# A change to a kernel

A Trainium2 kernel in raw Bass. Each change is traced through the code before it is run; then its result is given, and at the end why.

## The inputs

From the reference program:

~~~python
D_MODEL = 1024
BATCH = 1
SEQ = 256
DEPTH = 2
CHUNK = 64
Q_BLOCK = 128
NORM_EPS = 1e-6
D_RNN = D_MODEL
LRU_BLOCKS = 16
LRU_BLOCK_DIM = D_RNN // LRU_BLOCKS
CONV_WIDTH = 4
LRU_C = 8.0
DIFF_HEADS = 8
DIFF_HEAD_DIM = D_MODEL // DIFF_HEADS // 2
DIFF_WIDTH = DIFF_HEADS * 2 * DIFF_HEAD_DIM
SWA_Q_HEADS = 16
SWA_KV_HEADS = 2
SWA_HEAD_DIM = 64
SWA_GROUP = SWA_Q_HEADS // SWA_KV_HEADS
WINDOW = 128
WINDOW_CHUNKS = WINDOW // CHUNK
REL_BUCKETS = 32
REL_MAX_DISTANCE = 1024
N_ATTN_HEADS = DIFF_HEADS + SWA_Q_HEADS
N_BRANCHES = 3
PEER_HEADS = 8
PEER_N_KEYS = 128
PEER_N_EXPERTS = PEER_N_KEYS * PEER_N_KEYS
PEER_TOPK = 16
PEER_D_KEY = 256
PEER_HALF = PEER_D_KEY // 2
PEER_BLOCK = 128
SPLITS = (D_RNN, D_RNN, DIFF_WIDTH, DIFF_WIDTH, DIFF_WIDTH,
          SWA_Q_HEADS * SWA_HEAD_DIM, SWA_KV_HEADS * SWA_HEAD_DIM, SWA_KV_HEADS * SWA_HEAD_DIM)
D_IN_PROJ = sum(SPLITS)
kernel_name = "hybrid_lru_diffattn_swa_peer_block"
~~~

The reference program's inputs, by name, type and shape:

~~~text
x: float32 [1, 256, 1024]
rel_bias: float32 [32, 24]
final_norm_g: float32 [1024]
norm_mix_g: float32 [2, 1024]
w_in: float32 [2, 1024, 6400]
conv_w: float32 [2, 4, 1024]
conv_b: float32 [2, 1024]
lru_wx: float32 [2, 16, 64, 64]
lru_bx: float32 [2, 16, 64]
lru_wa: float32 [2, 16, 64, 64]
lru_ba: float32 [2, 16, 64]
lru_a_param: float32 [2, 1024]
diff_lambda: float32 [2, 4, 64]
diff_subln_g: float32 [2, 128]
swa_sinks: float32 [2, 16]
w_gate: float32 [2, 1024, 3072]
b_gate: float32 [2, 3072]
w_branch: float32 [2, 3, 1024, 1024]
w_out: float32 [2, 1024, 1024]
norm_ffn_g: float32 [2, 1024]
peer_wq: float32 [2, 1024, 2048]
peer_subkeys: float32 [2, 8, 2, 128, 128]
peer_u: float32 [2, 16384, 1024]
peer_v: float32 [2, 16384, 1024]
~~~

## The kernel

This version passes the check below. Parts that the changes do not touch are left out, as marked.

~~~python
import concourse.bass as bass
from concourse import mybir
from contextlib import ExitStack
import numpy as np
F32 = mybir.dt.float32
F32R = mybir.dt.float32r
U32 = mybir.dt.uint32
I32 = mybir.dt.int32
ALU = mybir.AluOpType
ACT = mybir.ActivationFunctionType
AX = mybir.AxisListType.X
P = 128
DEPTH = 2
SEQ = 256
D = 1024
DC = D // P
TT = SEQ // P
HEADS_DIFF = 8
# ... lines 19 to 29 left out
N_IN = 50
N_GATE = 24
N_BRANCH = 24
# ... lines 33 to 36 left out
T_LRUX, T_LRUG, T_DQ, T_DK, T_DV, T_SQ, T_SK, T_SV = 0, 8, 16, 24, 32, 40, 48, 49
# ... lines 38 to 40 left out
V_MIXG, V_CONVW, V_CONVB, V_BX, V_BA, V_APAR, V_BGATE, V_FFNG, V_SUBLN, N_VEC = 0, 8, 40, 48, 56, 64, 72, 96, 104, 105
# ... lines 42 to 52 left out
class Chain:
    def __init__(self, eng, sem, drains=False):
        self.eng, self.sem, self.drains = eng, sem, drains
# ... lines 56 to 66 left out
    def enter(self, turn, per):
        self.base, self.turn, self.per, self.n = self.base + self.n, turn, per, 0
    def leave(self, turns):
        assert self.n == self.per, (self.n, self.per)
        self.base, self.turn, self.n = self.base + turns * self.per, None, 0
def blocks_loop(eng, first, count, body):
    fours = count // 4
    if fours:
        with eng.Fori(0, fours) as n:
            for i in range(4):
                body(n * 4 + i, n * 4 + (first + i), (first + i) % 4, n, i)
    for b in range(4 * fours, count):
        body(b, first + b, (first + b) % 4, None, b - 4 * fours)
def trunk(nc, stream, vecs, cst, rel_bias, bucket_onehot, lam_consts, final_g, diff_lambda, sinks,
          lru_w, subkeys, x_in, out):
    top = ExitStack()
    def sb(stack, name, shape, dt=F32):
        return stack.enter_context(nc.sbuf_tensor(name, shape, dt))
    with top:
        sem_list = []
        def sem(name):
            s = top.enter_context(nc.semaphore(name))
            sem_list.append(s)
            return s
        x = sb(top, "x", [P, TT, D])
        consts = sb(top, "consts", [P, N_CST])
        vec = sb(top, "vec", [P, N_VEC])
# ... lines 94 to 96 left out
        h_hi = sb(top, "h_hi", [P, DC, SEQ], F32R)
        h_lo = sb(top, "h_lo", [P, DC, SEQ], F32R)
# ... lines 99 to 103 left out
        halfpow = sb(top, "halfpow", [P, 16])
        bank = [top.enter_context(nc.psum_tensor(f"bank{i}", [P, 512], F32)) for i in range(8)]
# ... lines 106 to 111 left out
        tdram = nc.dram_tensor("rel_line", (N_BIAS, N_REL), F32, kind="Internal").ap()
        hankel = nc.dram_tensor("rel_hankel", (N_BIAS, P, SEQ), F32, kind="Internal").ap()
# ... lines 114 to 116 left out
        w_used = sem("w_used")
        up_read = sem("up_read")
# ... lines 119 to 123 left out
        xr_done = sem("xr_done")
        tp_done = sem("tp_done")
        tp_read = sem("tp_read")
        h_done = sem("h_done")
        const_in = sem("const_in")
        vec_in = sem("vec_in")
        stored = sem("stored")
        once = sem("once")
        proj_done = sem("proj_done")
# ... lines 133 to 138 stand in the diff
        staged = sem("staged")
        scored, max_done, exp_done, attn_done = sem("scored"), sem("max_done"), sem("exp_done"), sem("attn_done")
        pt_done, pt_read, pv_done, pv_read = sem("pt_done"), sem("pt_read"), sem("pv_done"), sem("pv_read")
        pad_done = sem("pad_done")
        on_sum, on_pow, on_done, ot_done, ot_read = sem("on_sum"), sem("on_pow"), sem("on_done"), sem("ot_done"), sem("ot_read")
        o_hi_done, o_parts = sem("o_hi_done"), sem("o_parts")
        mix_done = sem("mix_done")
        x_done = sem("x_done")
        q_done, sc_done, sc_read = sem("q_done"), sem("sc_done"), sem("sc_read")
# ... lines 148 to 159 left out
        with ExitStack() as part:
            onehot_sb = sb(part, "onehot_sb", [32, N_REL])
            rel_sb = sb(part, "rel_sb", [32, N_BIAS])
            line_sb = sb(part, "line_sb", [N_BIAS, N_REL])
            with nc.Block() as block:
                @block.sync
                def _(sp):
# ... lines 167 to 173 left out
                    sp.dma_start(hankel, bass.AP(tdram.tensor, 0, [[N_REL, N_BIAS], [1, P], [1, SEQ]])).then_inc(stored, 16)
# ... lines 175 to 197 left out
        def split_hi(act, blk, ring):
            slot, sub = ring // 2, ring % 2
            if sub == 0:
                act.wait_ge(raw_in[slot], blk * 4 + (16 - 4 * ring))
            for k in range(2):
                act.wait_ge(w_used, blk * 2 + (k + 1))
                act.activation(w_hi[:, (ring % 2) * 2 + k, :], raw[:, slot, sub, 512 * k:512 * k + 512], ACT.Copy).then_inc(w_hi_done, 1)
        def split_half(dve, blk, ring, k):
            slot, sub = ring // 2, ring % 2
            q = (ring % 2) * 2 + k
            dve.wait_ge(w_hi_done, blk * 2 + (k + 1))
            dve.tensor_tensor(w_lo[:, q, :], raw[:, slot, sub, 512 * k:512 * k + 512], w_hi[:, q, :].bitcast(F32), ALU.subtract).then_inc(w_parts, 1)
        def split_lo(dve, blk, ring):
            for k in range(2):
                split_half(dve, blk, ring, k)
        def up_block(pe, blk, ring, n_up, ps, rhs_hi, rhs_lo):
            pe.wait_ge(up_read, n_up + 1)
            for k in range(2):
                q = (ring % 2) * 2 + k
                pe.wait_ge(w_parts, blk * 2 + (k + 9))
                for c in range(4):
                    hi, lo = w_hi[:, q, P * c:P * c + P], w_lo[:, q, P * c:P * c + P]
                    first, last = k == 0 and c == 0, k == 1 and c == 3
                    pe.matmul(ps, hi, rhs_hi(4 * k + c), start=first, stop=False)
                    pe.matmul(ps, hi, rhs_lo(4 * k + c), start=False, stop=False)
                    ins = pe.matmul(ps, lo, rhs_hi(4 * k + c), start=False, stop=last)
                ins.then_inc(w_used, 1)
        def down_block(pe, blk, ring, k_blk, acc, first, last):
            pe.wait_ge(a_parts, k_blk + 1)
            a = ring % 2
            for k in range(2):
                q = (ring % 2) * 2 + k
                pe.wait_ge(w_parts, blk * 2 + (k + 9))
# ... lines 231 to 236 left out
                ins.then_inc(w_used, 1)
        def table_of(act, ch, func):
            ch(act.activation(warm[:], halfpow[:, 0:1], func))
        def norm_act(act, ch):
            for t in range(TT):
                ch(act.activation(xr[:, t, :], x[:, t, :], ACT.Square, accum_out=ss[:, t:t + 1]))
            act.activation(rstd[:], ss[:], ACT.Copy, scale=1.0 / D, bias=EPS).then_inc(sums_done, 1)
# ... lines 244 to 246 left out
        def norm_dve(dve, ch, g_col, h):
            dve.wait_ge(rstd_done, 1)
            for t in range(TT):
                dve.tensor_scalar(xr[:, t, :], x[:, t, :], rstd[:, t:t + 1], None, ALU.mult).then_inc(xr_done, 1)
            dve.wait_ge(vec_in, VEC_LOADS)
            for c in range(DC):
                dve.wait_ge(tp_done, c + 1)
                dve.tensor_scalar(h[:, c, :], bank[4 + c % 2][:, 0:SEQ], vec[:, g_col + c:g_col + c + 1], None, ALU.mult).then_inc(tp_read, 1)
                dve.wait_ge(tp_read, c + 1)
                ch(dve.tensor_copy(h_hi[:, c, :], h[:, c, :]))
                dve.tensor_tensor(h_lo[:, c, :], h[:, c, :], h_hi[:, c, :].bitcast(F32), ALU.subtract).then_inc(h_done, 1)
        def norm_pe(pe):
            pe.wait_ge(xr_done, TT)
            for c in range(DC):
# ... lines 261 to 265 left out
        def part_hi(act, src, k, a):
            act.activation(a_hi[:, a, :], src(k), ACT.Copy).then_inc(a_hi_done, 1)
        def part_lo(dve, src, k, a):
            dve.wait_ge(a_hi_done, k + 1)
            dve.tensor_tensor(a_lo[:, a, :], src(k), a_hi[:, a, :].bitcast(F32), ALU.subtract).then_inc(a_parts, 1)
        def add_to_x(dve, acc, halves):
            dve.wait_ge(w_used, halves)
            for t in range(TT):
                for k in range(2):
                    part = x[:, t, 512 * k:512 * k + 512]
                    dve.tensor_tensor(part, part, acc[2 * t + k][:, :], ALU.add).then_inc(x_done, 1)
            dve.wait_ge(x_done, 2 * TT)
        def one(ap):
            return ap.rearrange("p o s -> p (o s)")
        with nc.Fori(0, DEPTH) as layer:
            with ExitStack() as part:
                proj = sb(part, "proj", [P, N_IN, SEQ])
                gates = sb(part, "gates", [P, N_GATE, SEQ])
                o_hi = sb(part, "o_hi", [P, N_BRANCH, SEQ], F32R)
                o_lo = sb(part, "o_lo", [P, N_BRANCH, SEQ], F32R)
                mix = sb(part, "mix", [P, DC, SEQ])
                v_nat = sb(part, "v_nat", [P, TT, D + P])
# ... lines 288 to 293 stand in the diff
                gate_x = v_nat[:].rearrange("p a b -> p (a b)")[:, 0:DC * SEQ].rearrange("p (a b) -> p a b", a=DC)
                prob = mix[:, 0:4, :].rearrange("p (a b) s -> p a b s", a=2)
                prob_t = mix[:, 4:8, :].rearrange("p (a b) (c s) -> p a (b c) s", a=2, c=2)
                o_nat = proj[:, T_DV:T_DV + 8, :].rearrange("p (a b) (c s) -> p a (b c) s", a=TT, c=2)
# ... lines 298 to 303 stand in the diff
                oss, orstd = small[:, 28:44], small[:, 44:60]
                nsink, lam_c = small[:, 64:80], small[:, 80:82]
                B_BR, B_OUT = N_IN + N_GATE, N_IN + N_GATE + N_BRANCH
                OUTS = (T_LRUG, T_DQ, T_SQ)
                VEC_LOADS = 5 * 16
                with nc.Block() as block:
                    @block.sync
                    def _(sp):
                        sp.sem_inc(w_parts, 8)
                        sp.dma_start(vec[:], vecs[bass.ds(layer, 1)].rearrange("o p c -> (o p) c")).then_inc(vec_in, 16)
                        sp.dma_start(hank[:, 0, 0, :], spread(diff_lambda[bass.ds(layer, 1)], 0, P)).then_inc(vec_in, 16)
                        sp.dma_start(nsink, spread(sinks[bass.ds(layer, 1)], 0, P)).then_inc(vec_in, 16)
                        sp.dma_start(lam_c, spread(lam_consts[bass.ds(layer, 1)], 0, P)).then_inc(vec_in, 16)
                        sp.dma_start(lru_ws, lru_w[bass.ds(layer, 1)].rearrange("o p a b c -> (o p) a b c")).then_inc(vec_in, 16)
                        before = B_BR // 2 + 2
                        load_pairs(sp, layer, 0, 0, before)
                        sp.wait_ge(lru_done, 1)
                        for g in range(2):
                            for side in range(2):
                                sp.dma_start(skd[64 * side:64 * side + 64, g, :], proj[64 * g:64 * g + 64, T_SK, :]).then_inc(sk_turned, 16)
                        with sp.Fori(0, 4) as n:
                            for s in range(2):
                                sp.wait_ge(scored, n * 4 + (2 * s + 2))
                                sp.dma_start(hank[:, s, 0, :], hankel[bass.ds(n * 2 + s, 1)].rearrange("h p f -> (h p) f")).then_inc(hank_in[s], 16)
                        with sp.Fori(4, 8) as n:
                            for s in range(2):
                                sp.wait_ge(scored, n * 4 + (2 * s + 2))
                                sp.dma_start(hank[:, s, :, :], hankel[bass.ds(n * 4 + (2 * s - HEADS_DIFF), 2)].rearrange("h p f -> p h f")).then_inc(hank_in[s], 16)
                        load_pairs(sp, layer, 0, before, MIX_BLOCKS // 2)
                    @block.gpsimd
                    def _(pool):
                        ch = Chain(pool, s_pool, drains=True)
                        norm_pool(pool)
                        pool.wait_ge(proj_done, N_IN + N_GATE)
# ... lines 338 to 341 left out
                        def unit_in(m, s, swa, g):
# ... lines 343 to 348 left out
                            else:
                                for c in range(2):
                                    r = slice(64 * c, 64 * c + 64)
                                    ch(pool.tensor_copy(qk[r, s, c, :], one(proj[r, bass.ds(m + T_DQ, 1), :])))
                                pool.tensor_copy(qk[:, s, 2, :], one(proj[:, bass.ds(m + T_DK, 1), :])).then_inc(staged, 1)
                        with pool.Fori(0, 4) as n:
                            ch.enter(n, 4)
                            for s in range(2):
                                unit_in(n * 2 + s, s, False, 0)
                        ch.leave(4)
                        pool.wait_ge(sk_turned, 64)
                        for g in range(2):
                            with pool.Fori(4 + 2 * g, 6 + 2 * g) as n:
                                ch.enter(n - (4 + 2 * g), 4)
                                for s in range(2):
                                    unit_in(n * 2 + s, s, True, g)
                            ch.leave(2)
# ... lines 366 to 368 left out
                    def _(act):
                        ch = Chain(act, s_act)
                        act.sem_inc(exp_done, 4)
                        norm_act(act, ch)
                        split_hi(act, 0, 0)
                        def project(first, count, func, bias):
                            def body(k, blk, ring, n, i):
                                split_hi(act, blk + 1, (ring + 1) % 4)
                                act.wait_ge(w_used, blk * 2 + 6)
                                dst = one((gates if bias else proj)[:, bass.ds(blk - (N_IN if bias else 0), 1), :])
                                b = vec[:, bass.ds(k + V_BGATE, 1)] if bias else 0.0
# ... lines 380 to 409 stand in the diff
                            act.wait_ge(vt_done, i + 1)
                            if i < 4:
                                act.activation(v_nat[:, i // 2, 512 * (i % 2):512 * (i % 2) + 512], bank[6 + i % 2][:, :], ACT.Copy).then_inc(vt_read, 1)
                            else:
                                act.activation(v_nat[:, :, D:D + P], bank[6][:, 0:SEQ].rearrange("p (a b) -> p a b", a=TT), ACT.Copy).then_inc(vt_read, 1)
                        def unit(m, s, swa):
                            for t in range(TT):
                                S = bank[2 + 2 * s + t][:, :].rearrange("p (a b) -> p a b", a=2)
                                lo, hi = (64 if swa and t else 0), P * (t + 1)
                                act.wait_ge(max_done, m * 2 + (t + 1))
                                act.wait_ge(pt_done, m * 2 + (t + 1))
                                if swa:
                                    act.activation(esink[:, 2 * t:2 * t + 2], esink[:, 2 * t:2 * t + 2], ACT.Exp)
                                for c in range(2):
                                    ins = act.activation(prob[:, t, c, lo:hi], S[:, c, lo:hi], ACT.Exp, scale=SCALE,
                                                         bias=nmax[:, 2 * t + c:2 * t + c + 1], accum_out=zsum[:, 2 * t + c:2 * t + c + 1])
                                ins.then_inc(exp_done, 1)
                            for t in range(TT):
                                act.wait_ge(pt_done, m * 2 + (t + 3))
                                T = bank[6 + t][:, :].rearrange("p (a b) -> p a b", a=4)
                                pick = slice(0, 2 * t + 2 if t else 1) if not swa else (slice(0, 4) if t else slice(0, 4, 2))
                                if not swa:
                                    pick = slice(0, t + 1)
                                act.activation(prob_t[:, t, pick, :], T[:, pick, :], ACT.Copy).then_inc(pt_read, 1)
                            for t in range(TT):
                                act.wait_ge(pv_done, m * 2 + (t + 1))
                                dst = one(proj[:, bass.ds(m + (T_SQ - HEADS_DIFF), 1), P * t:P * t + P]) if swa else one(o_nat[:, t, bass.ds(m, 1), :])
                                act.activation(dst, bank[6 + t][:, 0:P], ACT.Copy).then_inc(pv_read, 1)
                        for swa in (False, True):
                            if swa:
                                act.wait_ge(pad_done, 1)
                            with act.Fori(4 * swa, 4 * swa + 4) as n:
# ... lines 442 to 444 left out
                        act.activation(o_hi[:, 16:24, :], proj[:, T_SQ:T_SQ + 8, :], ACT.Copy).then_inc(o_hi_done, 1)
                        act.wait_ge(ot_read, 4)
                        act.activation(o_hi[:, 8:16, :], proj[:, T_DQ:T_DQ + 8, :], ACT.Copy).then_inc(o_hi_done, 1)
                        blocks_loop(act, B_BR, N_BRANCH, lambda k, blk, ring, n, i: split_hi(act, blk + 1, (ring + 1) % 4))
                        src = lambda k: one(mix[:, bass.ds(k, 1), :])
                        act.wait_ge(mix_done, 1)
                        part_hi(act, src, 0, B_OUT % 2)
                        def ahead(k, blk, ring, n, i):
                            split_hi(act, blk + 1, (ring + 1) % 4)
                            part_hi(act, src, k + 1, (ring + 1) % 2)
                        blocks_loop(act, B_OUT, N_OUT - 1, ahead)
                    @block.vector
                    def _(dve):
# ... lines 458 to 523 stand in the diff
                            for t in range(TT):
                                S = bank[2 + 2 * s + t][:, :].rearrange("p (a b) -> p a b", a=2)
                                lo, hi = (64 if swa and t else 0), P * (t + 1)
                                a = slice(2 * t, 2 * t + 2)
                                dve.wait_ge(scored, m * 2 + (t + 5))
                                ch(dve.tensor_reduce(top_s[:, a], S[:, :, lo:hi], AX, ALU.max))
                                if swa:
                                    ns = small[:, bass.ds(m * 2 + (64 - HEADS_SWA), 2)]
                                    ch(dve.scalar_tensor_tensor(out=nmax[:, a], in0=top_s[:, a], scalar=-SCALE, in1=ns, op0=ALU.mult, op1=ALU.min))
                                    dve.tensor_tensor(esink[:, a], nmax[:, a], ns, ALU.subtract).then_inc(max_done, 1)
                                else:
                                    dve.tensor_scalar(nmax[:, a], top_s[:, a], -SCALE, None, ALU.mult).then_inc(max_done, 1)
                            for t in range(TT):
                                lo, hi = (64 if swa and t else 0), P * (t + 1)
                                a = slice(2 * t, 2 * t + 2)
                                z0, z1 = rz[:, 2 * t:2 * t + 1], rz[:, 2 * t + 1:2 * t + 2]
                                dve.wait_ge(exp_done, m * 2 + (t + 5))
                                if swa:
                                    ch(dve.tensor_tensor(zsum[:, a], zsum[:, a], esink[:, a], ALU.add))
                                ch(dve.reciprocal(rz[:, a], zsum[:, a]))
                                if swa:
                                    dve.tensor_scalar(prob[:, t, 0, lo:hi], prob[:, t, 0, lo:hi], z0, None, ALU.mult)
                                    dve.tensor_scalar(prob[:, t, 1, lo:hi], prob[:, t, 1, lo:hi], z1, None, ALU.mult).then_inc(attn_done, 1)
                                else:
                                    dve.tensor_scalar(z1, z1, nlam, None, ALU.mult)
                                    ch(dve.tensor_scalar(prob[:, t, 0, lo:hi], prob[:, t, 0, lo:hi], z0, None, ALU.mult))
                                    dve.scalar_tensor_tensor(out=prob[:, t, 0, lo:hi], in0=prob[:, t, 1, lo:hi], scalar=z1, in1=prob[:, t, 0, lo:hi],
                                                             op0=ALU.mult, op1=ALU.add).then_inc(attn_done, 1)
# ... lines 552 to 566 left out
                        dve.tensor_scalar(oss, oss, 1.0 / P, EPS, ALU.mult, ALU.add).then_inc(on_sum, 1)
                        dve.wait_ge(on_pow, 1)
                        on = o_nat.rearrange("p a b s -> p (a b) s")
                        dve.tensor_tensor(on, on, spread(orstd.rearrange("p (a o) -> p a o", o=1), 2, P), ALU.mult).then_inc(on_done, 1)
                        for i in range(4):
                            t, h = i // 2, 4 * (i % 2)
                            dve.wait_ge(ot_done, i + 1)
                            dve.tensor_scalar(proj[:, T_DQ + h:T_DQ + h + 4, P * t:P * t + P], bank[2 + i][:, :].rearrange("p (a b) -> p a b", a=4),
                                              vec[:, V_SUBLN:V_SUBLN + 1], lam_c[:, 1:2], ALU.mult, ALU.mult).then_inc(ot_read, 1)
                        for k, b in ((2, 2), (3, 1)):
                            dve.wait_ge(o_hi_done, k)
                            dve.wait_ge(ot_read, 4)
                            dve.tensor_tensor(o_lo[:, 8 * b:8 * b + 8, :], proj[:, OUTS[b]:OUTS[b] + 8, :], o_hi[:, 8 * b:8 * b + 8, :].bitcast(F32), ALU.subtract).then_inc(o_parts, 1)
                        ch(dve.memset(mix[:, :, :], 0.0))
                        for b in range(3):
                            with dve.Fori(0, 2) as n:
                                ch.enter(n, 8)
                                for i in range(4):
                                    m = 4 * n + i
                                    blk = 4 * n + (B_BR + 8 * b + i)
                                    ring = (B_BR + 8 * b + i) % 4
                                    split_lo(dve, blk + 1, (ring + 1) % 4)
                                    dve.wait_ge(w_used, blk * 2 + 6)
                                    ins = dve.tensor_tensor(gated[:, i % 2, :], one(gates[:, bass.ds(m + 8 * b, 1), :]), bank[ring % 2][:, 0:SEQ], ALU.mult)
                                    ch(ins)
                                    dve.sem_inc(up_read, 1)
                                    acc = one(mix[:, bass.ds(m, 1), :])
                                    ch(dve.tensor_tensor(acc, acc, gated[:, i % 2, :], ALU.add))
                            ch.leave(2)
                        dve.sem_inc(mix_done, 1)
                        src = lambda k: one(mix[:, bass.ds(k, 1), :])
                        part_lo(dve, src, 0, B_OUT % 2)
                        def ahead(k, blk, ring, n, i):
                            split_lo(dve, blk + 1, (ring + 1) % 4)
                            part_lo(dve, src, k + 1, (ring + 1) % 2)
                        blocks_loop(dve, B_OUT, N_OUT - 1, ahead)
                        add_to_x(dve, bank[2:6], 2 * MIX_BLOCKS + 4)
                    @block.tensor
                    def _(pe):
                        pe.sem_inc(w_used, 4)
                        pe.sem_inc(up_read, 2)
                        pe.sem_inc(scored, 4)
                        pe.sem_inc(pt_done, 2)
# ... lines 610 to 626 stand in the diff
                                pe.wait_ge(vt_read, i - 1)
                            for j in range(4 if i < 4 else 2):
                                src = proj[:, T_DV + 4 * (i % 2) + j, P * (i // 2):P * (i // 2) + P] if i < 4 else proj[:, T_SV, P * j:P * j + P]
# ... lines 630 to 636 stand in the diff
                            pe.wait_ge(exp_done, m * 2 + 2)
                            for t in range(TT):
                                S = bank[2 + 2 * s + t][:, :].rearrange("p (a b) -> p a b", a=2)
                                lo, hi = (64 if swa and t else 0), P * (t + 1)
                                f = P if t == 0 else 0
                                for c in range(2):
                                    pe.matmul(S[:, c, lo:hi], flip8, hank[:, s, c if swa else 0, lo + f:hi + f], start=True, stop=False)
                                    pe.matmul(S[:, c, lo:hi], qk[:, s, c, P * t:P * t + P], qk[:, s, 2, lo:hi], start=False, stop=False)
                                    if swa and t:
                                        pe.matmul(S[:, c, 64:128], row_hi, neg, start=False, stop=False)
# ... lines 647 to 700 left out
            with ExitStack() as part:
                A = sb(part, "A", [P, KEYS, SEQ])
# ... lines 703 to 728 left out
                B_U, B_V = N_WQ, N_WQ + N_U
                VEC_LOADS = 16
                with nc.Block() as block:
                    @block.sync
                    def _(sp):
                        sp.sem_inc(w_parts, 8)
                        sp.dma_start(vec[:], vecs[bass.ds(layer, 1)].rearrange("o p c -> (o p) c")).then_inc(vec_in, 16)
# ... lines 736 to 741 left out
                    def _(act):
# ... lines 743 to 745 left out
                        def read_up(dst, func):
                            def body(k, blk, ring, n, i):
                                split_hi(act, blk + 1, (ring + 1) % 4)
                                act.wait_ge(w_used, blk * 2 + 6)
                                act.activation(one(dst(k)), bank[ring % 2][:, 0:SEQ], func).then_inc(up_read, 1)
                            return body
                        blocks_loop(act, 0, N_WQ, read_up(lambda k: q_t[:, bass.ds(k, 1), :] if not isinstance(k, int) else q_t[:, k:k + 1, :], ACT.Copy))
                        for i in range(8):
                            act.wait_ge(sc_done, i + 1)
                            act.activation(score[:, 4 * i:4 * i + 4, :].rearrange("p a b -> p (a b)"), bank[2 + i % 6][:, :], ACT.Copy).then_inc(sc_read, 1)
# ... lines 756 to 759 left out
                        def stage_lists(p, s):
                            act.activation(lists[:, s, :, :], score[:, bass.ds(p * 2, 2), :], ACT.Copy).then_inc(lists_in, 1)
# ... lines 762 to 765 left out
                        def read_gelu(k, ring):
                            act.wait_ge(w_used, (k + B_U) * 2 + 6)
                            act.activation(one(A[:, bass.ds(k, 1), :]), bank[ring % 2][:, 0:SEQ], ACT.Gelu_apprx_tanh).then_inc(up_read, 1)
# ... lines 769 to 780 left out
                        for k in range(30, 36):
# ... lines 782 to 785 left out
                            if k == 35:
                                act.wait_ge(cand_done, 1)
                                act.activation(lists[:, 0, 0, 0:N_CAND], cand[:, 0, :], ACT.Copy).then_inc(cand_in, 1)
                            read_gelu(k, ring)
                        with act.Fori(0, UNITS - 1) as n:
                            for i in range(4):
                                k, ring = n * 4 + (36 + i), (B_U + 36 + i) % 4
                                split_hi(act, k + (B_U + 1), (ring + 1) % 4)
                                if i == 3:
                                    act.wait_ge(cand_top, n + 1)
                                    act.activation(one(sel_s[:, bass.ds(n, 1), :]), best[:, 0, 0, :], ACT.Copy)
                                    act.activation(lists[:, 0, 0, 0:N_CAND], one(cand[:, bass.ds(n + 1, 1), :]), ACT.Copy).then_inc(cand_in, 1)
# ... lines 798 to 801 left out
                        act.activation(sel_s[:, UNITS - 1, :], best[:, 0, 0, :], ACT.Copy).then_inc(cand_in, 1)
                        read_gelu(100, (B_U + 100) % 4)
                        act.wait_ge(soft_in, 1)
                        act.activation(sel_s, sel_s, ACT.Exp).then_inc(soft_out, 1)
# ... lines 806 to 809 left out
                        src = lambda k: one(A[:, bass.ds(k, 1), :])
# ... lines 811 to 817 left out
                    def _(dve):
# ... lines 819 to 823 left out
                        with dve.Fori(0, 8) as n:
                            dve.sem_clear(s_dve)
                            for s in range(2):
# ... lines 827 to 831 left out
                                half = lambda j: split_half(dve, n * 4 + (B_U + 1 + 2 * s + j // 2), (1 + 2 * s + j // 2) % 4, j % 2)
# ... lines 833 to 870 left out
                        with dve.Fori(0, UNITS) as n:
                            dve.sem_clear(s_dve)
                            half = lambda j: split_half(dve, n * 4 + (B_U + 37 + j // 2), (1 + j // 2) % 4, j % 2)
# ... lines 874 to 895 left out
                            dve.tensor_tensor(hit, hit, spread(cand_i[:, bass.ds(n, 1), :], 1, TOPK), ALU.mult).then_inc(s_dve, 1)
# ... lines 897 to 902 left out
                        half = lambda j: split_half(dve, B_U + 101 + j // 2, (1 + j // 2) % 4, j % 2)
# ... lines 904 to 919 left out
                        dve.tensor_tensor(picks[:, 2, :, :].rearrange("p a (h k) -> p (a h) k", h=PEER_HEADS), sel_s,
                                          spread(best_f[:].rearrange("p (u o) -> p u o", o=1), 2, TOPK), ALU.mult).then_inc(routed, 1)
# ... lines 922 to 929 left out
                        dve.wait_ge(up_read, 2 + B_V)
# ... lines 931 to 936 left out
                        def weigh(g, s):
                            dve.wait_ge(g_done, g + 1)
                            a = A[:, :, bass.ds(g * 4, 4)]
                            dve.tensor_tensor(a, a, bank[2 + s][:, :].rearrange("p (k j) -> p j k", k=4), ALU.mult).then_inc(g_read, 1)
# ... lines 941 to 949 left out
                        src = lambda k: one(A[:, bass.ds(k, 1), :])
# ... lines 951 to 957 left out
                    def _(pe):
                        pe.sem_inc(w_used, 4)
                        pe.sem_inc(up_read, 2)
                        norm_pe(pe)
                        pe.wait_ge(h_done, DC)
                        h_rhs = (lambda c: h_hi[:, c, :], lambda c: h_lo[:, c, :])
                        body = lambda k, blk, ring, n, i: up_block(pe, blk, ring, blk, bank[ring % 2][:, 0:SEQ], *h_rhs)
                        blocks_loop(pe, 0, N_WQ, body)
                        pe.wait_ge(up_read, 2 + N_WQ)
# ... lines 967 to 993 left out
        with ExitStack() as part:
            xr = sb(part, "xr", [P, TT, D])
            g_all = sb(part, "g_all", [P, D])
            with nc.Block() as block:
# ... lines 998 to 1011 left out
                def _(dve):
                    dve.wait_ge(const_in, 16)
                    dve.wait_ge(rstd_done, 1)
                    for t in range(TT):
                        dve.scalar_tensor_tensor(out=xr[:, t, :], in0=x[:, t, :], scalar=rstd[:, t:t + 1], in1=g_all[:],
                                                 op0=ALU.mult, op1=ALU.mult).then_inc(x_done, 1)
# ... lines 1018 to 1068 left out
~~~

## The check

Each version is built for the chip and then run in the instruction-level simulator with its race detector on. The run must end, and the outputs must be finite and agree with the reference within bounds. A version can fail by a data race, a semaphore race, a deadlock, NaN or inf, wrong values, a read of memory that it has not written, or a refusal by the build. The simulator fills memory that was never written with NaN and refuses most reads of bytes that still belong to an earlier tile. The race detector takes semaphore waits and drains, with what follows from them, as order. Queue order serves between TensorE's matmuls and transposes, except in the row-tile case below; on another engine it does not order a compute instruction's write after an earlier compute instruction's read, whatever the distance. It also counts as data races, when nothing orders them, two engines on one PSUM bank and 32-partition quadrant, reads included; two matmuls from different row tiles of one tiling mode into one bank and quadrant; and two Pool instructions in which different Q7 cores both read or both write the same 16 partitions, the cores being counted from each operand's start partition. A wait on an engine's compute instruction covers its earlier compute instructions. Most reads of SBUF or PSUM bytes last written under another tensor's name are refused, padding included.

## Change 1, to the kernel above

~~~diff
--- before.py
+++ after.py
@@ -133,6 +133,7 @@
         lam_sum, lam_exp, lam_done = sem("lam_sum"), sem("lam_exp"), sem("lam_done")
         conv_done, lru_mm, lru_sig = sem("conv_done"), sem("lru_mm"), sem("lru_sig")
         lru_xg, lru_exp, lru_u, lru_sqrt, lru_done = sem("lru_xg"), sem("lru_exp"), sem("lru_u"), sem("lru_sqrt"), sem("lru_done")
+        lru_out = sem("lru_out")
         vt_done, vt_read = sem("vt_done"), sem("vt_read")
         sk_turned = sem("sk_turned")
         hank_in = [sem(f"hank_in{i}") for i in range(2)]
@@ -288,6 +289,7 @@
                 hank = sb(part, "hank", [P, 2, 2, SEQ])
                 qk = sb(part, "qk", [P, 2, 3, SEQ])
                 small = sb(part, "small", [P, 96])
+                lru_st = sb(part, "lru_st", [P, 2, 2, P])
                 xr = mix[:].rearrange("p (a b) s -> p a (b s)", a=TT)
                 lru_ws = qk[:].rearrange("p a b s -> p (a b s)")[:, 0:D].rearrange("p (m i c) -> p m i c", i=2, c=64)
                 lamv = hank[:, 0, 0, :].rearrange("p (a b) -> p a b", a=4)
@@ -298,6 +300,8 @@
                 o_sq = proj[:, T_DK:T_DK + 8, :].rearrange("p (a b) (c s) -> p a (b c) s", a=TT, c=2)
                 skd = proj[:, T_LRUX:T_LRUX + 2, :]
                 gated = hank[:, 0, :, :]
+                a_sq = hank[:, 1, :, :]
+                log_a2 = small[:, 84:92]
                 top_s, nmax, zsum, rz, esink = [small[:, 4 * i:4 * i + 4] for i in range(5)]
                 nlam, lsum, lam_e = small[:, 20:21], small[:, 22:24], small[:, 24:26]
                 log_a, ls_e, ls_z, ls_p = [small[:, 28 + 8 * i:36 + 8 * i] for i in range(4)]
@@ -380,30 +384,48 @@
                                 act.activation(dst, bank[ring % 2][:, 0:SEQ], func, bias=b).then_inc(up_read, 1)
                             blocks_loop(act, first, count, body)
                         project(T_LRUX, 8, ACT.Copy, False)
+                        act.wait_ge(lam_sum, 1)
+                        act.activation(lam_e, lsum, ACT.Exp)
+                        act.activation(ls_e, ls_e, ACT.Exp).then_inc(lam_exp, 1)
                         table_of(act, ch, ACT.Gelu_apprx_tanh)
                         project(T_LRUG, 8, ACT.Gelu_apprx_tanh, False)
-                        project(T_DQ, N_IN - T_DQ, ACT.Copy, False)
+                        table_of(act, ch, ACT.Sigmoid)
+                        def read_proj(blk, ring):
+                            act.wait_ge(w_used, blk * 2 + 6)
+                            act.activation(one(proj[:, bass.ds(blk, 1), :]), bank[ring % 2][:, 0:SEQ], ACT.Copy).then_inc(up_read, 1)
+                        with act.Fori(0, 4) as n:
+                            for i in range(4):
+                                blk = n * 4 + (T_DQ + i)
+                                split_hi(act, blk + 1, (i + 1) % 4)
+                                if i % 2:
+                                    k = i // 2
+                                    m = n * 2 + k
+                                    act.wait_ge(lru_mm, m + 3)
+                                    act.activation(one(gate_x[:, bass.ds(m, 1), :]), bank[2 + k][:, 0:SEQ], ACT.Sigmoid, bias=vec[:, bass.ds(n * 2 + (V_BX + k), 1)])
+                                    act.activation(one(proj[:, bass.ds(n * 2 + (T_LRUX + k), 1), :]), bank[2 + k][:, SEQ:2 * SEQ], ACT.Sigmoid, bias=vec[:, bass.ds(n * 2 + (V_BA + k), 1)]).then_inc(lru_sig, 1)
+                                read_proj(blk, i)
+                        act.wait_ge(lam_done, 1)
+                        table_of(act, ch, ACT.Exp)
+                        with act.Fori(0, 4) as n:
+                            for i in range(4):
+                                blk = n * 4 + (T_DV + i)
+                                split_hi(act, blk + 1, (i + 1) % 4)
+                                if i % 2:
+                                    k = i // 2
+                                    m = n * 2 + k
+                                    act.wait_ge(lru_xg, m + 1)
+                                    ga = one(proj[:, bass.ds(m, 1), :])
+                                    act.activation(one(gate_x[:, bass.ds(m, 1), :]), ga, ACT.Tanh, scale=small[:, bass.ds(n * 2 + (28 + k), 1)])
+                                    act.activation(a_sq[:, k, :], ga, ACT.Exp, scale=small[:, bass.ds(n * 2 + (84 + k), 1)])
+                                    act.activation(ga, ga, ACT.Exp, scale=small[:, bass.ds(n * 2 + (28 + k), 1)]).then_inc(lru_exp, 1)
+                                read_proj(blk, i)
+                        project(48, 2, ACT.Copy, False)
+                        act.wait_ge(lru_u, DC)
+                        act.activation(gate_x, gate_x, ACT.Sqrt, scale=-1.0).then_inc(lru_sqrt, 1)
                         table_of(act, ch, ACT.Sigmoid)
                         project(N_IN, N_GATE, ACT.Sigmoid, True)
                         act.wait_ge(up_read, 2 + N_IN + N_GATE)
                         act.sem_inc(proj_done, N_IN + N_GATE)
-                        with act.Fori(0, DC // 2) as n:
-                            for s in range(2):
-                                act.wait_ge(lru_mm, n * 2 + (s + 1))
-                                act.activation(one(gate_x[:, bass.ds(n * 2 + s, 1), :]), bank[2 + s][:, 0:SEQ], ACT.Sigmoid, bias=vec[:, bass.ds(n * 2 + (V_BX + s), 1)])
-                                act.activation(one(proj[:, bass.ds(n * 2 + (T_LRUX + s), 1), :]), bank[2 + s][:, SEQ:2 * SEQ], ACT.Sigmoid, bias=vec[:, bass.ds(n * 2 + (V_BA + s), 1)]).then_inc(lru_sig, 1)
-                        act.wait_ge(lam_sum, 1)
-                        act.activation(lam_e, lsum, ACT.Exp)
-                        act.activation(ls_e, ls_e, ACT.Exp).then_inc(lam_exp, 1)
-                        act.wait_ge(lam_done, 1)
-                        act.wait_ge(lru_xg, 1)
-                        act.wait_ge(lru_sig, DC)
-                        with act.Fori(0, DC) as m:
-                            ga = one(proj[:, bass.ds(m, 1), :])
-                            act.activation(one(gate_x[:, bass.ds(m, 1), :]), ga, ACT.Tanh, scale=small[:, bass.ds(m + 28, 1)])
-                            act.activation(ga, ga, ACT.Exp, scale=small[:, bass.ds(m + 28, 1)]).then_inc(lru_exp, 1)
-                        act.wait_ge(lru_u, 1)
-                        act.activation(gate_x, gate_x, ACT.Sqrt, scale=-2.0).then_inc(lru_sqrt, 1)
                         act.wait_ge(lru_done, 1)
                         act.activation(o_hi[:, 0:8, :], proj[:, T_LRUG:T_LRUG + 8, :], ACT.Copy).then_inc(o_hi_done, 1)
                         for i in range(5):
@@ -458,66 +480,97 @@
                         ch = Chain(dve, s_dve)
                         norm_dve(dve, ch, V_MIXG, proj[:, 0:DC, :])
                         split_lo(dve, 0, 0)
-                        blocks_loop(dve, 0, B_BR, lambda k, blk, ring, n, i: split_lo(dve, blk + 1, (ring + 1) % 4))
+                        ch(dve.memset(lru_st[:], 0.0))
+                        blocks_loop(dve, 0, 4, lambda k, blk, ring, n, i: split_lo(dve, blk + 1, (ring + 1) % 4))
                         for i in range(2):
+                            split_lo(dve, 5 + i, 1 + i)
                             ch(dve.tensor_tensor(gated[:, 1, 64 * i:64 * i + 64], lamv[:, 2 * i, :], lamv[:, 2 * i + 1, :], ALU.mult))
                             ch(dve.tensor_reduce(lsum[:, i:i + 1], gated[:, 1, 64 * i:64 * i + 64], AX, ALU.add))
+                        split_lo(dve, 7, 3)
                         apar = vec[:, V_APAR:V_APAR + DC]
                         ch(dve.tensor_scalar(ls_p, apar, -1.0, None, ALU.mult))
                         dve.tensor_tensor(ls_e, apar, ls_p, ALU.min).then_inc(lam_sum, 1)
                         ch(dve.tensor_scalar(nsink, nsink, -1.0, None, ALU.mult))
-                        dve.wait_ge(proj_done, N_IN + N_GATE)
-                        with dve.Fori(0, DC) as m:
-                            ch.enter(m, 3)
-                            src = one(proj[:, bass.ds(m, 1), :])
-                            dst = one(mix[:, bass.ds(m, 1), :])
-                            ch(dve.tensor_scalar(dst, src, vec[:, bass.ds(m + (V_CONVW + 24), 1)], vec[:, bass.ds(m + V_CONVB, 1)], ALU.mult, ALU.add))
-                            for j in (2, 1, 0):
-                                back = 3 - j
-                                ins = dve.scalar_tensor_tensor(out=one(mix[:, bass.ds(m, 1), back:SEQ]), in0=one(proj[:, bass.ds(m, 1), 0:SEQ - back]),
-                                                               scalar=vec[:, bass.ds(m + (V_CONVW + 8 * j), 1)], in1=one(mix[:, bass.ds(m, 1), back:SEQ]),
-                                                               op0=ALU.mult, op1=ALU.add)
-                                if j:
-                                    ch(ins)
-                            ins.then_inc(conv_done, 1)
-                        ch.leave(DC)
+                        split_lo(dve, 8, 0)
+                        half = lambda j: split_half(dve, 9 + j // 2, (1 + j // 2) % 4, j % 2)
+                        half(0)
                         dve.wait_ge(lam_exp, 1)
                         ch(dve.tensor_scalar(ls_z, ls_e, 2.0, None, ALU.add))
                         ch(dve.reciprocal(ls_z, ls_z))
+                        half(1)
                         ch(dve.tensor_tensor(ls_z, ls_z, ls_e, ALU.mult))
                         ch(dve.tensor_tensor(ls_e, ls_z, ls_z, ALU.mult))
+                        half(2)
                         ch(dve.tensor_scalar(ls_p, ls_e, 1.0 / 15, None, ALU.mult))
                         for odd in (13, 11, 9, 7, 5, 3):
                             ch(dve.scalar_tensor_tensor(out=ls_p, in0=ls_p, scalar=1.0 / odd, in1=ls_e, op0=ALU.add, op1=ALU.mult))
+                            if odd in (11, 7, 3):
+                                half({11: 3, 7: 4, 3: 5}[odd])
                         ch(dve.scalar_tensor_tensor(out=ls_p, in0=ls_p, scalar=1.0, in1=ls_z, op0=ALU.add, op1=ALU.mult))
                         ch(dve.tensor_scalar(ls_z, apar, 0.0, LRU_C, ALU.min, ALU.mult))
+                        half(6)
                         ch(dve.scalar_tensor_tensor(out=log_a, in0=ls_p, scalar=-2.0 * LRU_C, in1=ls_z, op0=ALU.mult, op1=ALU.add))
+                        dve.tensor_scalar(log_a2, log_a, 2.0, None, ALU.mult)
                         ch(dve.tensor_tensor(nlam, lam_e[:, 1:2], lam_e[:, 0:1], ALU.subtract))
                         dve.tensor_tensor(nlam, nlam, lam_c[:, 0:1], ALU.subtract).then_inc(lam_done, 1)
-                        dve.wait_ge(lru_sig, DC)
-                        dve.tensor_tensor(mix[:, :, :], mix[:, :, :], gate_x, ALU.mult).then_inc(lru_xg, 1)
-                        dve.wait_ge(lru_exp, DC)
-                        den = hank[:].rearrange("p a b s -> p (a b) s")
-                        for half in range(2):
-                            u = gate_x[:, 4 * half:4 * half + 4, :]
-                            ch(dve.tensor_scalar(den, u, -1.0, 1.0, ALU.mult, ALU.add))
-                            ch(dve.reciprocal(den, den))
-                            ins = dve.tensor_tensor(u, u, den, ALU.mult)
-                            if half:
-                                ins.then_inc(lru_u, 1)
-                            else:
-                                ch(ins)
+                        for j in range(7, 12):
+                            half(j)
+                        dve.wait_ge(up_read, 2 + T_LRUG)
+                        with dve.Fori(0, 4) as n:
+                            ch.enter(n, 2 * 3)
+                            for k in range(2):
+                                m = n * 2 + k
+                                half = lambda j: split_half(dve, n * 4 + (15 + 2 * k + j // 2), (3 + 2 * k + j // 2) % 4, j % 2)
+                                dve.wait_ge(lru_mm, m + 1)
+                                for b in range(2):
+                                    r = slice(64 * b, 64 * b + 64)
+                                    dve.tensor_copy(lru_st[r, k, :, r], lru_ws[r, bass.ds(m, 1), :, :].rearrange("p o i c -> p (o i) c"))
+                                half(0)
+                                ch(dve.tensor_scalar(one(mix[:, bass.ds(m, 1), :]), one(proj[:, bass.ds(m, 1), :]), vec[:, bass.ds(n * 2 + (V_CONVW + 24 + k), 1)],
+                                                     vec[:, bass.ds(n * 2 + (V_CONVB + k), 1)], ALU.mult, ALU.add))
+                                for j in (2, 1, 0):
+                                    back = 3 - j
+                                    half(back)
+                                    ins = dve.scalar_tensor_tensor(out=one(mix[:, bass.ds(m, 1), back:SEQ]), in0=one(proj[:, bass.ds(m, 1), 0:SEQ - back]),
+                                                                   scalar=vec[:, bass.ds(n * 2 + (V_CONVW + 8 * j + k), 1)], in1=one(mix[:, bass.ds(m, 1), back:SEQ]),
+                                                                   op0=ALU.mult, op1=ALU.add)
+                                    if j:
+                                        ch(ins)
+                                ins.then_inc(conv_done, 1)
+                        ch.leave(4)
+                        split_lo(dve, 31, 3)
+                        split_lo(dve, 32, 0)
+                        with dve.Fori(0, 4) as n:
+                            for k in range(2):
+                                m = n * 2 + k
+                                g, c = one(gate_x[:, bass.ds(m, 1), :]), one(mix[:, bass.ds(m, 1), :])
+                                split_lo(dve, n * 4 + (33 + 2 * k), (1 + 2 * k) % 4)
+                                dve.wait_ge(lru_sig, m + 3)
+                                dve.tensor_tensor(c, c, g, ALU.mult).then_inc(lru_xg, 1)
+                                split_lo(dve, n * 4 + (34 + 2 * k), (2 + 2 * k) % 4)
+                                dve.wait_ge(lru_exp, m + 1)
+                                dve.scalar_tensor_tensor(out=g, in0=a_sq[:, k, :], scalar=1.0, in1=g, op0=ALU.add, op1=ALU.mult).then_inc(lru_u, 1)
+                        for b in range(49, 53):
+                            split_lo(dve, b, b % 4)
                         dve.wait_ge(lru_sqrt, 1)
-                        dve.wait_ge(lru_xg, 1)
-                        ch(dve.tensor_tensor(mix[:, :, :], mix[:, :, :], gate_x, ALU.mult))
-                        with dve.Fori(0, DC) as m:
-                            ch.enter(m, 2)
-                            h = one(gate_x[:, bass.ds(m, 1), :])
-                            ch(dve.tensor_tensor_scan(h, one(proj[:, bass.ds(m, 1), :]), one(mix[:, bass.ds(m, 1), :]), 0.0, ALU.mult, ALU.add))
-                            g = one(proj[:, bass.ds(m + T_LRUG, 1), :])
-                            ch(dve.tensor_tensor(g, g, h, ALU.mult))
-                        ch.leave(DC)
+                        with dve.Fori(0, 4) as n:
+                            ch.enter(n, 2 * 2)
+                            for k in range(2):
+                                m = n * 2 + k
+                                half = lambda j: split_half(dve, n * 4 + (53 + 2 * k + j // 2), (1 + 2 * k + j // 2) % 4, j % 2)
+                                h, c, g = one(gate_x[:, bass.ds(m, 1), :]), one(mix[:, bass.ds(m, 1), :]), one(proj[:, bass.ds(m + T_LRUG, 1), :])
+                                half(0)
+                                ch(dve.tensor_tensor(c, c, h, ALU.mult))
+                                half(1)
+                                half(2)
+                                ch(dve.tensor_tensor_scan(h, one(proj[:, bass.ds(m, 1), :]), c, 0.0, ALU.mult, ALU.add))
+                                half(3)
+                                dve.tensor_tensor(g, g, h, ALU.mult).then_inc(lru_out, 1)
+                        ch.leave(4)
+                        dve.wait_ge(lru_out, DC)
                         dve.sem_inc(lru_done, 1)
+                        for b in range(69, 75):
+                            split_lo(dve, b, b % 4)
                         dve.wait_ge(o_hi_done, 1)
                         dve.tensor_tensor(o_lo[:, 0:8, :], proj[:, T_LRUG:T_LRUG + 8, :], o_hi[:, 0:8, :].bitcast(F32), ALU.subtract).then_inc(o_parts, 1)
                         def unit(m, s, swa):
@@ -610,17 +663,22 @@
                         pe.sem_inc(pv_read, 2)
                         norm_pe(pe)
                         pe.wait_ge(h_done, DC)
-                        blocks_loop(pe, 0, B_BR, lambda k, blk, ring, n, i: up_block(
-                            pe, blk, ring, blk, bank[ring % 2][:, 0:SEQ], lambda c: h_hi[:, c, :], lambda c: h_lo[:, c, :]))
-                        for m in range(DC):
-                            pe.wait_ge(conv_done, m + 1)
-                            if m >= 2:
-                                pe.wait_ge(lru_sig, m - 1)
-                            for kind in range(2):
-                                for b in range(2):
-                                    r = slice(64 * b, 64 * b + 64)
-                                    ins = pe.matmul(bank[2 + m % 2][r, SEQ * kind:SEQ * kind + SEQ], lru_ws[r, m, kind, :], mix[r, m, :], start=True, stop=True)
-                            ins.then_inc(lru_mm, 1)
+                        body = lambda k, blk, ring, n, i: up_block(pe, blk, ring, blk, bank[ring % 2][:, 0:SEQ], lambda c: h_hi[:, c, :], lambda c: h_lo[:, c, :])
+                        blocks_loop(pe, 0, T_DQ, body)
+                        pe.sem_inc(lru_mm, 2)
+                        pe.sem_inc(lru_sig, 2)
+                        with pe.Fori(0, 4) as n:
+                            for i in range(4):
+                                body(None, n * 4 + (T_DQ + i), i, n, i)
+                                if i % 2 == 0:
+                                    s = i // 2
+                                    m = n * 2 + s
+                                    pe.wait_ge(conv_done, m + 1)
+                                    pe.wait_ge(lru_sig, m + 1)
+                                    for kind in range(2):
+                                        ins = pe.matmul(bank[2 + s][:, SEQ * kind:SEQ * kind + SEQ], lru_st[:, s, kind, :], one(mix[:, bass.ds(m, 1), :]), start=True, stop=True)
+                                    ins.then_inc(lru_mm, 1)
+                        blocks_loop(pe, T_DV, B_BR - T_DV, body)
                         pe.wait_ge(lru_done, 1)
                         for i in range(5):
                             if i >= 2:
@@ -630,7 +688,7 @@
                                 ins = pe.transpose(bank[6 + i % 2][:, P * j:P * j + P], src, ident)
                             ins.then_inc(vt_done, 1)
                         pe.wait_ge(vt_read, 5)
-                        pe.wait_ge(lru_sig, DC)
+                        pe.wait_ge(lru_sig, DC + 2)
                         def scores(m, s, swa):
                             pe.wait_ge(staged, m + 1)
                             pe.wait_ge(hank_in[s], m * 8 + (16 - 8 * s))
~~~

### Trace

1. The diff in order.
- New semaphore `lru_out`.
- New SBUF tensor `lru_st` [P,2,2,P], 2048 bytes per partition.
- New views `a_sq` = `hank[:,1,:,:]` and `log_a2` = `small[:,84:92]`.
- ACT: the Exp for lambda moves between `project(T_LRUX, ...)` and `project(T_LRUG, ...)`. The LRU sigmoids are woven into blocks 16..31 and Tanh/Exp into 32..47, then Sqrt and the gate projection (`lru_mm`, `lru_sig`, `lru_xg`, `lru_exp`, `lru_u`, `lru_sqrt`; banks 0 to 3).
- DVE: the single loop of splits over 74 blocks is cut up and its halves are spread among the lambda work, convolution, gating and scan (`w_hi_done`, `w_parts`, `lam_sum`, `lam_exp`, `conv_done`, `lru_mm`, `lru_out`).
- PE: blocks 0..15 first, then `sem_inc` of `lru_mm` and `lru_sig` by 2, then blocks 16..31 with the gate matmuls into banks 2 and 3, then 32..73. A later wait becomes `lru_sig` >= DC + 2.

2. New names. `lru_st` grows SBUF by 2 KiB; the total cannot be formed because allocations are left out. `log_a2` covers columns 84..91 of 96, past `lam_c` at 80..81, with no overlap. `a_sq` is hank slot 1, and SP's first load into hank for attention follows `sp.wait_ge(lru_done, 1)`. `lamv` and `gated` lie in slot 0. No clash.

3. Does DVE still split every block once and in order, with the right ring?
- `split_lo(dve, 0, 0)`, then `blocks_loop(dve, 0, 4, ...)` gives 1..4.
- `split_lo(dve, 5 + i, 1 + i)` gives 5 and 6, then 7 and 8.
- `half = lambda j: split_half(dve, 9 + j // 2, (1 + j // 2) % 4, j % 2)` is called with j = 0, 1, 2, then 3, 4, 5 at odd = 11, 7, 3, then 6, then 7..11. The last, j = 11, is block 9 + 5 = 14, k = 1.
- The convolution loop uses `n * 4 + (15 + 2 * k + j // 2)`: n=0 k=0 gives 15 and 16, n=1 k=0 gives 19 and 20, n=3 k=1 gives 29 and 30. Ring (3 + 2k + j//2) % 4 is 3 for 15.
- Then 31, 32; 33..48; 49..52; 53..68; 69..74.
Order and ring are right, and the total of 75 blocks matches the old one.

4. Does the early lambda exchange stall? ACT reaches `act.wait_ge(lam_sum, 1)` after reading block 7, having done `split_hi` for block 8. DVE increments `lam_sum` after splitting block 7, which needs only ACT's high part of block 7. DVE then splits 8 and calls `half(0)` on block 9, which needs ACT's `split_hi(9)` in the body for block 8. ACT gets there after issuing the Exps that raise `lam_exp`, so the two engines release each other. The ACT write of `lam_e` is covered by `lam_exp` on the next ACT instruction, since a wait covers earlier ones of its engine. Closed.

5. Do splits 9..14 and `dve.wait_ge(up_read, 2 + T_LRUG)` complete? Split 14 needs ACT's `split_hi(14)` in body 13, needing `w_used` for block 12, whose halves DVE has already given. `up_read` >= 10 means the initial 2 plus reads of blocks 0..7. It is met, and proj 0..7 is then written before the convolution reads it.

6. Counters on entry to the convolution loop. `w_parts` starts at 8 (`sp.sem_inc(w_parts, 8)`), and each half adds 1. After blocks 0..14 it is 8 + 30 = 38. `lru_mm` is 0: its printed increments are `pe.sem_inc(lru_mm, 2)` and `ins.then_inc(lru_mm, 1)`, both on PE.

7. Can the first trip of that loop start? n=0, k=0, m=0 runs `dve.wait_ge(lru_mm, m + 1)`, i.e. `lru_mm` >= 1, before the `tensor_copy` calls into `lru_st` and before `half(0)`. `half(0)` here is block 15, k = 0. So DVE gives nothing for block 15 until PE raises `lru_mm`.

8. Where does PE raise it? `blocks_loop(pe, 0, T_DQ, body)` comes first, and `T_DQ` is 16, so it issues blocks 0..15: 16 // 4 = 4 trips of the Fori and no tail. Its last trip, n=3 i=3, is block 15. `up_block` there does `pe.wait_ge(up_read, 16)`, met once block 13 is read, and then `pe.wait_ge(w_parts, blk * 2 + (k + 9))` with blk = 15, k = 0: the value needed is 39. `pe.sem_inc(lru_mm, 2)` stands after that loop in PE's program, so PE has not executed it.

9. Is some other release possible? `w_parts` is raised by SP's 8 and by `split_half` on DVE; at 38 it needs half 0 of block 15. ACT can perform `split_hi` for 15 in body 14, but that raises only `w_hi_done`; it then waits for PE's block 15 in body 15. `lru_mm` must begin at 0, because before the change ACT's `act.wait_ge(lru_mm, n * 2 + (s + 1))` for m = 0 needed exactly the first matmul's increment to guard bank 2. No printed line raises it on another engine, and the other `pe.sem_inc` lines at the head raise `w_used`, `up_read`, `scored`, `pt_done` and `pv_read`. The cycle is closed: PE waits for DVE's split of 15, and DVE waits for PE's increment after 15. No timing avoids it, since both waits sit in fixed program order on their engines.

10. Remaining places, briefly. `lru_st` is zeroed by `ch(dve.memset(lru_st[:], 0.0))` before the diagonal copies, and each copy fills [64,2,64] from an equally shaped view. The matmul takes [128,128] fp32 weights and 256 columns into half a bank, so it is legal. `ch.enter(n, 2 * 3)` counts one `tensor_scalar` and two taps per k, which is 6; the scan loop counts 4. Sqrt with scale -1.0 on tanh times (1 + a²) replaces the old division form, and -tanh(log a)(1 + a²) equals 1 - a², so the algebra holds. `lru_sig` >= 10 at the end matches 2 + 8.

11. Could an earlier fault pre-empt the stall? Up to it, the changed work is the memset of `lru_st`, which carries `ch`, the lambda chain, whose dependent steps carry `ch` or a semaphore, and the splits of step 3. Nothing there shows a race, and the new operands look legal. The forecast is a hang in layer 0, with PE waiting at block 15 for `w_parts` 39 while DVE waits for `lru_mm` 1. It is certain on every schedule.

Verdict before the run: it deadlocks (chance of passing: 3 in 100).

### Result

The version deadlocked.

~~~text
DeadlockException: Deadlock detected!
simulate(): machine quiescent with 29 timeline(s) still parked — deadlock:
  core 0 I-3232: parked on SemWait { wait: SyncWait { sync_type: semaphore, id: 103, ant_name: Some("w_parts"), wait_mode: sem_ge_reg, wait_value: None, wait_reg: Some("PE_tmp_3229") }, receive_overhead_ns: 29 }
  core 0 I-373: parked on SemWait { wait: SyncWait { sync_type: semaphore, id: 121, ant_name: Some("proj_done"), wait_mode: sem_ge_imm, wait_value: Some(74), wait_reg: None }, receive_overhead_ns: 8 }
  core 0 I-7504: parked on SemWait { wait: SyncWait { sync_type: semaphore, id: 103, ant_name: Some("w_parts"), wait_mode: sem_ge_reg, wait_value: None, wait_reg: Some("SP_tmp_246") }, receive_overhead_ns: 0 }
  core 0 I-7557: parked on SemWait { wait: SyncWait { sync_type: semaphore, id: 104, ant_name: Some("w_used"), wait_mode: sem_ge_reg, wait_value: None, wait_reg: Some("Activation_tmp_804") }, receive_overhead_ns: 4 }
  core 0 I-7620: pa
~~~

## Trying a fix

Steps 6 to 9 already found it. The cut message parks I-3232 on `w_parts` through `PE_tmp_3229`, which is PE at block 15 needing 39 where step 6 counts 38; DVE's wait for `lru_mm` 1 is not in the visible part. The two credits must precede PE's blocks.

~~~diff
--- before.py
+++ after.py
@@ -665,7 +665,7 @@
                         pe.wait_ge(h_done, DC)
                         body = lambda k, blk, ring, n, i: up_block(pe, blk, ring, blk, bank[ring % 2][:, 0:SEQ], lambda c: h_hi[:, c, :], lambda c: h_lo[:, c, :])
-                        blocks_loop(pe, 0, T_DQ, body)
                         pe.sem_inc(lru_mm, 2)
                         pe.sem_inc(lru_sig, 2)
+                        blocks_loop(pe, 0, T_DQ, body)
                         with pe.Fori(0, 4) as n:
                             for i in range(4):
~~~

`lru_mm` reaches 2 before PE needs block 15, so DVE's first two units start. At unit m DVE then needs the matmul of m - 2, which follows block 12 + 2m, while splits through 14 + 2m are already given. Counts and space stay as they were. The waits through blocks 32 to 74 also trace closed. The remaining risk is a race or wrong value in the woven gating that the stall hid, or something in left-out lines. Chance of passing: 85 in 100.

The patched version passed the check.

The run confirms that the moved lines cure the stall and that nothing later on the simulated path fails; the patched version was not run on a chip. It gives up no part of the change. The cause says "The two credits must precede PE's blocks": only the `lru_mm` credit has to come early, and only before block 15's wait. PE's own first wait on `lru_sig` follows block 16, so that line could have stayed.

## Why change 1 failed

The rule comes from the code: a credit must be given before its giver waits for work that the consumer does only after that credit. Before the change DVE split blocks 0 to 74, all that the projections use, ahead of the convolution, and `lru_mm` was only waited for by ACT after its projections, so no starting credit was needed. A chip would hang too: the two waits stand in fixed program order on two engines, and the Trainium skill names unsatisfiable semaphore waits as a cause of hangs.

The trace in hindsight. The forecast of the trace was right, and steps 6 to 9 decided it. The runs bear out step 9 that nothing else raises `lru_mm` in time, and step 11 that nothing fails before the stall. The points of step 10 on the copies into `lru_st`, the matmul shapes and the Tanh algebra were never reached in the failing run; the patched version keeps those lines and passes. The SBUF total in step 2 rested on left-out lines, and both versions were built.

To carry over. When a change interleaves a loop that an engine also feeds, list for each starting credit the last block its giver must finish first, and check that block's inputs against the work that waits for the credit.
